# A change to a kernel

A Trainium2 kernel in raw Bass. Each change is traced through the code before it is run; then its result is given, and at the end why.

## The inputs

From the reference program:

~~~python
D_MODEL = 2048
BATCH = 1
SEQ = 256
DEPTH = 2
GRID_W = 64
CTX_LEN = 256
N_MIXERS = 2
N_SSD = (DEPTH + 1) // 2
N_MLA = DEPTH // 2
SSD_EXPAND = 2
D_INNER = SSD_EXPAND * D_MODEL
SSD_HEAD_DIM = 64
SSD_HEADS = D_INNER // SSD_HEAD_DIM
SSD_GROUPS = 8
SSD_STATE = 128
SSD_CONV = 5
SSD_CHUNK = 128
SSD_GN = SSD_GROUPS * SSD_STATE
CONV_CH = D_INNER + 2 * SSD_GN
SSD_IN = 2 * D_INNER + 2 * SSD_GN + 2 * SSD_HEADS
DT_MIN = 1e-3
DT_MAX = 1e-1
MLA_HEADS = 16
Q_RANK = 512
KV_RANK = 512
QK_NOPE = 128
QK_ROPE = 64
V_DIM = 128
MLA_GATE = MLA_HEADS * V_DIM
MLA_IN = Q_RANK + KV_RANK + QK_ROPE + MLA_GATE
ATTN_BLOCK = 128
ROPE_BASE = 10000.0
ALPHA = (2 * DEPTH) ** 0.25
BETA = (8 * DEPTH) ** -0.25
LN_EPS = 1e-5
RMS_EPS = 1e-6
kernel_name = 'hybrid_ssd_mla_deepnorm_prefix'
_drawn_inputs = setup_inputs
def setup_inputs(seed: int = 0) -> dict:
    key = jax.random.key(seed)
    ks = iter(jax.random.split(key, 40))
    def nrm(shape, scale):
        return jax.random.normal(next(ks), shape, jnp.float32) * scale
    def unif(shape, lo, hi):
        return jax.random.uniform(next(ks), shape, jnp.float32, lo, hi)
    dt0 = jnp.exp(unif((N_SSD, 2, SSD_HEADS), math.log(DT_MIN), math.log(DT_MAX)))
    return {
        'x': nrm((BATCH, SEQ, D_MODEL), 1.0),
        'c': nrm((BATCH, D_MODEL), 1.0),
        'ctx': nrm((BATCH, CTX_LEN, D_MODEL), 1.0),
        'c_ctx': nrm((D_MODEL,), 1.0),
        'ada_w': nrm((DEPTH, D_MODEL, 3 * D_MODEL), D_MODEL ** -0.5),
        'ada_b': nrm((DEPTH, 3 * D_MODEL), 0.02),
        'ln_g': 1.0 + nrm((DEPTH, D_MODEL), 0.05),
        'ln_b': nrm((DEPTH, D_MODEL), 0.02),
        'ssd_w_in': nrm((N_SSD, D_MODEL, SSD_IN), D_MODEL ** -0.5),
        'ssd_conv_w': nrm((N_SSD, SSD_CONV, CONV_CH), SSD_CONV ** -0.5),
        'ssd_conv_b': nrm((N_SSD, CONV_CH), 0.02),
        'ssd_dt_bias': dt0 + jnp.log(-jnp.expm1(-dt0)),
        'ssd_a_log': jnp.log(unif((N_SSD, 2, SSD_HEADS), 1.0, 16.0)),
        'ssd_d': 1.0 + nrm((N_SSD, SSD_HEADS), 0.1),
        'ssd_norm_w': 1.0 + nrm((N_SSD, D_INNER), 0.05),
        'ssd_w_out': nrm((N_SSD, D_INNER, D_MODEL), BETA * D_INNER ** -0.5),
        'mla_w_in': nrm((N_MLA, D_MODEL, MLA_IN), D_MODEL ** -0.5),
        'mla_q_norm': 1.0 + nrm((N_MLA, Q_RANK), 0.05),
        'mla_kv_norm': 1.0 + nrm((N_MLA, KV_RANK), 0.05),
        'mla_w_uq': nrm((N_MLA, Q_RANK, MLA_HEADS * (QK_NOPE + QK_ROPE)), Q_RANK ** -0.5),
        'mla_w_ukv': nrm((N_MLA, KV_RANK, MLA_HEADS * (QK_NOPE + V_DIM)), KV_RANK ** -0.5),
        'mla_w_o': nrm((N_MLA, MLA_GATE, D_MODEL), BETA * MLA_GATE ** -0.5),
    }
def setup_inputs(seed=0):
    import zlib
    import numpy as np
    out = dict(_drawn_inputs(seed))
    spreads = {}
    factors = {'ctx': 3.468,
     'ada_b': 5.238,
     'ssd_conv_b': 8.0,
     'ssd_d': 8.0,
     'ssd_norm_w': 5.28,
     'mla_q_norm': 8.0,
     'mla_kv_norm': 8.0}
    for name, (base, spread) in spreads.items():
        noise = np.random.default_rng([zlib.crc32(name.encode()), seed]).standard_normal(out[name].shape)
        drawn = base * np.exp(spread * noise) if base else spread * noise
        out[name] = __import__('jax').numpy.asarray(drawn.astype(out[name].dtype))
    for name, factor in factors.items():
        out[name] = (out[name] * factor).astype(out[name].dtype)
    return out
~~~

## The kernel

This version passes the check below. Parts that the changes do not touch are left out, as marked.

~~~python
from contextlib import ExitStack
import numpy as np
import concourse.bass as bass
from concourse import mybir
F32 = mybir.dt.float32
F32R = mybir.dt.float32r
ALU = mybir.AluOpType
ACT = mybir.ActivationFunctionType
AX = mybir.AxisListType
P = 128
D = 2048
KT = D // P
T = 512
TC = 256
NC = T // P
GROUPS = 8
GT = 4
HG = 8
HD = 64
TAPS = 5
RING = 4
UNIT = 1024
RANK = 512
HEADS = 16
SCALE = (128 + 64) ** -0.5
ALPHA = 4 ** 0.25
LN_EPS = 1e-5
RMS_EPS = 1e-6
DT_UNITS = 2
PROJ_UNITS = 20
WOUT_AT = DT_UNITS + GROUPS * PROJ_UNITS
WOUT_UNITS = 16
EARLY = WOUT_UNITS - 2
EARLY_FROM = 4
MLA_AT = WOUT_AT + 4 * WOUT_UNITS
GATE_UNITS = 32
LATENT_UNITS = 18
HEAD_AT = MLA_AT + GATE_UNITS + LATENT_UNITS
HEAD_UNITS = 7
WO_AT = HEAD_AT + 4 * HEAD_UNITS
WO_UNITS = 8
UNITS = WO_AT + 4 * WO_UNITS
SPLIT_AHEAD = 3
# ... lines 44 to 49 left out
XCM = 4
ADAL = 64
ADA_K = D // GROUPS
ADA_UNITS = 16
ADA_DOTS = 8
CONV_AT = 0
NORM_AT = CONV_AT + GROUPS * 36
ADA0_AT = NORM_AT + 32
ADAL_AT = ADA0_AT + 32
LNG_AT = ADAL_AT + 64
LNB_AT = LNG_AT + 16
QN_AT = LNB_AT + 16
KVN_AT = QN_AT + 4
COND_AT = KVN_AT + 4
PARS = COND_AT + 32
DT_ROW, WST_ROW, ECS_ROW, ETOT_ROW, A_ROW, D_ROW = 0, 8, 16, 24, 32, 40
TAB_ROWS = 41
LINKS_PER_GROUP = 49
STEPS = [(0, 0), (0, 1), (0, 2), (0, 3), (1, 1), (1, 0), (1, 3), (1, 2)]
DIAG = [0, 1, 3, 2]
READS_STATE = [n for n in range(8) if n not in (0, 4)]
MAKES_STATE = [n for n in range(8) if n not in (3, 7)]
SUM_BANK = [3, 6]
SCORE_BANK = [4, 5, 0, 1]
X_BANK = [6, 7, 4, 5]
class Step:
    def __init__(self, eng, sem):
        self.eng, self.sem, self.base, self.n = eng, sem, 0, 0
    def link(self, ins):
        self.n += 1
        ins.then_inc(self.sem, 1)
        self.eng.wait_ge(self.sem, self.base + self.n)
    def enter(self, i, start, per):
        self.base, self.n = i * per + start, 0
    def leave(self, turns, start, per):
        assert self.n == per, f"{self.n} links in a turn"
        self.base, self.n = start + turns * per, 0
def program(nc, hbm):
    with ExitStack() as ctx:
        def sem(name):
            return ctx.enter_context(nc.semaphore(name))
        place = [-(-nc.sbuf_base // 32) * 32]
        def sb(name, shape, dtype=F32):
            t = nc.alloc_sbuf_tensor_at(name, [P] + shape, dtype, offset=place[0])
            place[0] += int(np.prod(shape)) * 4
            place[0] = -(-place[0] // 32) * 32
            assert place[0] <= nc.sbuf_usable_end, (name, place[0])
            return t
# ... lines 98 to 110 left out
        stat = sb("stat", [64])
# ... lines 112 to 127 left out
        xbc = sb("xbc", [6, T])
# ... lines 129 to 154 left out
        r_x = sb("r_x", [2, D])
# ... lines 156 to 190 left out
        rows1 = sb("rows1", [2, D])
        bn_out = sb("bn_out", [2, 24])
        ps = ctx.enter_context(nc.psum_tensor("ps", [P, 8, T], F32))
# ... lines 194 to 200 left out
        hi_ready, lo_ready, w_used = sem("hi_ready"), sem("lo_ready"), sem("w_used")
# ... lines 202 to 213 left out
        conv_done, silu_done = sem("conv_done"), sem("silu_done")
# ... lines 215 to 242 left out
        hq_act, hq_dve = sem("hq_act"), sem("hq_dve")
        qrot_full, qr_ready = sem("qrot_full"), sem("qr_ready")
        s_full, max_ready, p_ready, p_scaled = (
            sem("s_full"), sem("max_ready"), sem("p_ready"), sem("p_scaled"))
        pt_full, pt_ready, o_full, o_taken, ogh_ready, ogl_ready = (
            sem("pt_full"), sem("pt_ready"), sem("o_full"), sem("o_taken"),
            sem("ogh_ready"), sem("ogl_ready"))
        out_taken, rows1_loaded, fvar_ready, froot_ready, out_ready, stored = (
            sem("out_taken"), sem("rows1_loaded"), sem("fvar_ready"), sem("froot_ready"),
            sem("out_ready"), sem("stored"))
        dve_step = sem("dve_step")
# ... lines 254 to 256 left out
            def load_unit(s, slot, first=False):
                if not first:
                    sp.wait_ge(lo_ready, s - RING + 1)
                sp.dma_start(raw[:, slot, :], hbm["stream"][s]).then_inc(raw_loaded[slot], 16)
# ... lines 261 to 290 left out
            def load_ada(g, n):
                for u in (2 * n, 2 * n + 1):
                    if u >= 2:
                        sp.wait_ge(ada_used, g * ADA_UNITS * ADA_DOTS + (u - 1) * ADA_DOTS)
                    elif not isinstance(g, int) or g > 0:
                        sp.wait_ge(ada_used, g * ADA_UNITS * ADA_DOTS + (u - 1) * ADA_DOTS)
                    sp.dma_start(ada[:, u % 2], hbm["ada"][g * ADA_UNITS + u]).then_inc(ada_loaded[u % 2], 16)
            def load_cond(g):
                if not isinstance(g, int) or g > 0:
                    sp.wait_ge(ada_used, g * ADA_UNITS * ADA_DOTS)
                sp.dma_start(condg[:], hbm["cond_groups"][g].to_broadcast([P, 2, ADA_K])).then_inc(condg_loaded, 16)
            def load_group(g):
                for j in range(PROJ_UNITS):
                    load_unit(DT_UNITS + PROJ_UNITS * (g + 1) + j, (DT_UNITS + j) % RING)
                    if j == 6:
                        load_cond(g)
                    if j % 2 == 0 and j >= 8:
                        load_ada(g, j // 2 - 4)
                load_ada(g, 6)
                load_ada(g, 7)
# ... lines 311 to 353 left out
        def _(pool):
            def low(s, slot):
                pool.wait_ge(hi_ready, s + 1)
                nc.gpsimd.tensor_tensor(w_lo[:, slot], raw[:, slot], w_hi[:, slot].bitcast(F32),
                                        ALU.subtract).then_inc(lo_ready, 1)
            def low_u(layer, buffers):
                for k in range(KT):
                    pool.wait_ge(uhi_ready, layer * KT + k + 1)
                    nc.gpsimd.tensor_tensor(u_lo[:, k], buffers[:, k % 2], u_hi[:, k].bitcast(F32),
                                            ALU.subtract).then_inc(u_ready, 1)
            ahead = DT_UNITS + PROJ_UNITS + SPLIT_AHEAD
            for s in range(ahead):
                if s == DT_UNITS:
                    low_u(0, utmp0)
                low(s, s % RING)
            def group(g, proj):
                for j in range(PROJ_UNITS):
                    if 2 <= j < 2 + NC:
                        c = j - 2
                        pool.wait_ge(xtok_ready, g * NC + NC)
                        pool.wait_ge(yt_full, g * GT)
                        pool.wait_ge(slice_ready, g + 1)
                        heads = lambda ap: ap.rearrange("p (h d) -> p h d", h=HG)
                        nc.gpsimd.tensor_tensor(heads(y[:, c]), heads(xtok[:, c]), gt[:, D_ROW, :].unsqueeze(
                            2).to_broadcast([P, HG, HD]), ALU.mult).then_inc(dx_ready, 1)
                    h, odd = divmod(j, 2)
                    if odd and h < 8:
                        c = DIAG[h // 2]
                        pool.wait_ge(slice_ready, g + 1)
                        pool.wait_ge(seg_full, g * 8 + h)
                        for n, a in enumerate((a_hi, a_lo)):
                            for d in range(2):
                                heads = a[:, 2 * c + d, h % 2 * 4:h % 2 * 4 + 4].bitcast(F32)
                                ins = nc.gpsimd.tensor_tensor(
                                    am[:, n, d], tri[:, d].bitcast(F32).unsqueeze(1).to_broadcast([P, 4, P]),
                                    heads.unsqueeze(2).to_broadcast([P, 4, P]), ALU.mult)
                        ins.then_inc(am_ready, 1)
                    if proj:
                        low(g * PROJ_UNITS + (ahead + j), (ahead + j) % RING)
                    elif 0 <= j - EARLY_FROM < EARLY:
                        s = WOUT_AT + SPLIT_AHEAD + j - EARLY_FROM
                        low(s, s % RING)
            pool.wait_ge(consts_ready, 1)
            group(0, True)
            with pool.Fori(1, GROUPS - 1) as i:
                group(i, True)
            group(GROUPS - 1, False)
            at = WOUT_AT + SPLIT_AHEAD + EARLY
            end = MLA_AT + SPLIT_AHEAD
            with pool.Fori(0, (end - at) // RING) as i:
                for q in range(RING):
                    low(i * RING + (at + q), (at + q) % RING)
            for s in range(end - (end - at) % RING, end):
                low(s, s % RING)
            low_u(1, utmp1)
            with pool.Fori(0, (UNITS - end) // RING) as i:
                for q in range(RING):
                    low(i * RING + (end + q), (end + q) % RING)
            for s in range(UNITS - (UNITS - end) % RING, UNITS):
                low(s, s % RING)
        @block.scalar
        def _(act):
            def split_high(s, slot, turn=None, first=False):
                act.wait_ge(raw_loaded[slot], 16 * turn)
                if not first:
                    act.wait_ge(w_used, s - RING + 1)
                nc.scalar.activation(w_hi[:, slot], raw[:, slot], ACT.Copy).then_inc(hi_ready, 1)
            def split_at(base, off, n):
                s = base + off
                split_high(s if n is None else n * RING + s, s % RING,
                           turn=(s // RING + 1) if n is None else n + (s // RING + 1),
                           first=n is None and s < RING)
            act.wait_ge(par_loaded, 16)
            nc.scalar.activation(cond[:], par[:, COND_AT:COND_AT + 32].rearrange("p (k v) -> p k v", v=2),
                                 ACT.Silu).then_inc(cond_ready, 1)
            act.wait_ge(cond_loaded, 16)
            nc.scalar.activation(cond_rows[:], cond_rows[:], ACT.Silu).then_inc(cond_ready, 1)
            for s in range(DT_UNITS):
                split_at(0, s, None)
# ... lines 433 to 451 left out
            def evac_tile(g, t):
                act.wait_ge(w_used, DT_UNITS + PROJ_UNITS * g + 2 * t + 2)
                if not (isinstance(g, int) and g == 0 and t < 2):
                    act.wait_ge(conv_done, 6 * g + t - 1)
                else:
                    act.wait_ge(pads_clear, 1)
                nc.scalar.activation(pad[:, t % 2, :, 2:2 + TC],
                                     ps[:, t % 4].rearrange("p (s n) -> p s n", s=2),
                                     ACT.Copy).then_inc(tile_evac, 1)
                act.wait_ge(tile_evac, 10 * g + t + 1)
                act.wait_ge(taps_ready, g + 1)
                if not (isinstance(g, int) and g == 0):
                    act.wait_ge(silu_done, 6 * g)
                    act.wait_ge(xt_full, NC * g)
                    act.wait_ge(bt_full, g)
                    act.wait_ge(cbs_ready, g)
                nc.scalar.activation(xbc[:, t].rearrange("p (s n) -> p s n", s=2), pad[:, t % 2, :, 0:TC],
                                     ACT.Identity, scale=convg[:, 5 * t:5 * t + 1],
                                     bias=convg[:, 30 + t:31 + t]).then_inc(tap_ready, 1)
            def silu_tiles(g):
                for t in range(6):
                    act.wait_ge(conv_done, 6 * g + t + 1)
                    nc.scalar.activation(xbc[:, t], xbc[:, t], ACT.Silu).then_inc(silu_done, 1)
            def silu_z(g):
                for c in range(NC):
                    act.wait_ge(w_used, DT_UNITS + PROJ_UNITS * (g + 1))
                    nc.scalar.activation(sz[:, c], ps[:, c], ACT.Silu).then_inc(tile_evac, 1)
            for j in range(PROJ_UNITS):
                split_at(DT_UNITS, j + SPLIT_AHEAD, None)
                if j % 2 == 0 and 2 <= j < 14:
                    evac_tile(0, j // 2 - 1)
                if j == 5:
                    act.wait_ge(cs_diff, 1)
                    nc.scalar.activation(tab[:, ECS_ROW:ECS_ROW + 8].rearrange("p r h -> p (r h)"), ps[:, 5], ACT.Exp).then_inc(cs_exp, 1)
                    nc.scalar.activation(tab[:, ETOT_ROW:ETOT_ROW + 8].rearrange("p r h -> p (r h)"), ps[:, 6], ACT.Exp).then_inc(cs_exp, 1)
                    nc.scalar.activation(xw[:], xw[:], ACT.Exp).then_inc(cs_exp, 1)
            silu_tiles(0)
            silu_z(0)
            def y_high(u):
                u = u % WOUT_UNITS
                nc.scalar.activation(yr_hi[:, u % 2], y_all[:, 2 * u:2 * u + 2], ACT.Copy).then_inc(yhi_ready, 1)
            def group(g, proj):
                for j in range(PROJ_UNITS):
                    if not proj and j == EARLY_FROM - 1:
                        act.wait_ge(bt_full, GROUPS)
                        act.wait_ge(cbs_ready, GROUPS)
                        act.wait_ge(y_loaded[0], 16)
                        y_high(0)
                    if not proj and 0 <= j - EARLY_FROM < EARLY:
                        u = j - EARLY_FROM
                        s = WOUT_AT + u + SPLIT_AHEAD
                        split_high(s, s % RING, turn=s // RING + 1)
# ... lines 504 to 506 left out
                    if proj:
                        s = DT_UNITS + PROJ_UNITS + j + SPLIT_AHEAD
                        act.wait_ge(raw_loaded[s % RING], 16 * (s // RING + 1) + g * 16 * (PROJ_UNITS // RING))
                        act.wait_ge(w_used, g * PROJ_UNITS + (s - RING + 1))
                        nc.scalar.activation(w_hi[:, s % RING], raw[:, s % RING], ACT.Copy).then_inc(hi_ready, 1)
                        if j % 2 == 0 and 2 <= j < 14:
# ... lines 513 to 517 left out
                            act.wait_ge(gated, NC * g)
                            nc.scalar.activation(xtok[:, c], ps[:, X_BANK[c]], ACT.Copy).then_inc(xtok_ready, 1)
                    if j == 2:
                        act.wait_ge(bt_full, g + 1)
                        act.wait_ge(st_full, 6 * g)
                        nc.scalar.activation(btok[:].rearrange("p c n -> p (c n)"), ps[:, 6], ACT.Copy).then_inc(btok_ready, 1)
                    if j == 3:
                        act.wait_ge(condg_loaded, 16 * g + 16)
                        nc.scalar.activation(condg[:], condg[:], ACT.Silu).then_inc(condg_ready, 1)
                    if j % 2 == 0 and 2 <= j < 18:
                        h = j // 2 - 1
                        act.wait_ge(seg_full, 8 * g + h + 1)
                        act.wait_ge(yd_full, 8 * g + max(h - 1, 0))
                        nc.scalar.activation(em[:, h % 2].rearrange("p a n -> p (a n)"), ps[:, 4 + h % 2],
                                             ACT.Exp).then_inc(decay_ready, 1)
                    if j in (13, 15, 17, 19):
                        m = (j - 13) // 2
                        c = STEPS[4 + m][1]
                        act.wait_ge(gated, NC * g + m + 1)
                        nc.scalar.activation(sz[:, c], y[:, c], ACT.Square,
                                             accum_out=stat[:, c:c + 1]).then_inc(sq_done, 1)
                act.wait_ge(var_ready, g + 1)
                nc.scalar.activation(stat[:, 8:12], stat[:, 4:8], ACT.Sqrt).then_inc(root_ready, 1)
                if proj:
                    silu_tiles(g + 1)
                    silu_z(g + 1)
                for k in range(GT):
                    act.wait_ge(yt_full, GT * g + k + 1)
                    dst = y_t[:, k] if proj else y_all[:, GT * g + k]
                    nc.scalar.activation(dst, ps[:, 4 + k], ACT.Copy, scale=normg[:, k:k + 1]).then_inc(yt_evac, 1)
                if proj:
                    act.wait_ge(yt_evac, GT * g + GT)
                    act.dma_start(hbm["y"][g], y_t[:]).then_inc(y_spilled, 16)
            group(0, True)
            with act.Fori(1, GROUPS - 1) as i:
                group(i, True)
            group(GROUPS - 1, False)
            act.wait_ge(yt_evac, GT * GROUPS)
            y_high(EARLY)
            for b in range(4):
# ... lines 558 to 568 left out
            act.wait_ge(lnvar_ready, 1)
            nc.scalar.activation(stat[:, 20:24], stat[:, 16:20], ACT.Sqrt).then_inc(lnroot_ready, 1)
            for k in range(KT):
                act.wait_ge(utmp_ready, k + 1)
                nc.scalar.activation(u_hi[:, k], utmp1[:, k % 2], ACT.Copy).then_inc(uhi_ready, 1)
            with act.Fori(0, 4) as i:
                for t in range(4):
                    for half in range(2):
                        s = MLA_AT + 2 * t + half + SPLIT_AHEAD
                        split_high(i * 8 + s, s % RING, turn=i * 2 + (s // RING + 1))
                    act.wait_ge(w_used, i * 8 + (MLA_AT + 2 * t + 2))
                    nc.scalar.activation(gates[:, bass.ds(i * 4 + t, 1), :].rearrange("p a n -> p (a n)"),
                                         ps[:, t, 0:TC], ACT.Silu).then_inc(gt_taken, 1)
            lat = MLA_AT + GATE_UNITS
            for j in range(LATENT_UNITS):
                s = lat + j + SPLIT_AHEAD
                split_high(s, s % RING, turn=s // RING + 1)
                if j % 2 == 1:
                    t = j // 2
                    act.wait_ge(w_used, lat + j + 1)
                    if t == 0:
                        act.wait_ge(x1_ready, 1)
# ... lines 591 to 610 left out
            for b in range(4):
                for j in range(HEAD_UNITS):
                    s = HEAD_AT + b * HEAD_UNITS + j + SPLIT_AHEAD
                    split_high(s, s % RING, turn=s // RING + 1)
                    if j < 2:
                        act.wait_ge(w_used, s - SPLIT_AHEAD + 1)
                        act.wait_ge(s_full, 8 * b)
                        nc.scalar.activation(qn[:, 2 * j:2 * j + 2].rearrange("p a n -> p (a n)"), ps[:, j], ACT.Copy).then_inc(hq_act, 1)
                    if j in (3, 4):
                        act.wait_ge(w_used, s - SPLIT_AHEAD + 1)
                        for n in range(2):
                            nc.scalar.activation(kn[:, 2 * (j - 3) + n], ps[:, 3 + 2 * (j - 3) + n], ACT.Copy).then_inc(hq_act, 1)
                act.wait_ge(w_used, HEAD_AT + HEAD_UNITS * (b + 1))
                act.wait_ge(o_full, 4 * b)
                for n in range(2):
                    nc.scalar.activation(v[:, n], ps[:, n], ACT.Copy).then_inc(hq_act, 1)
                def exp_scores(n):
                    m = 8 * b + n
                    act.wait_ge(max_ready, m + 1)
                    if m >= 2:
                        act.wait_ge(pt_full, m - 1)
                    nc.scalar.activation(prob[:, n % 2], ps[:, SCORE_BANK[n % 4]], ACT.Exp, bias=stat[:, 32 + n:33 + n],
                                         scale=SCALE, accum_out=stat[:, 40 + n:41 + n]).then_inc(p_ready, 1)
                def gated_high(hh):
                    act.wait_ge(o_taken, 4 * b + hh + 1)
                    nc.scalar.activation(og_hi[:, 4 * b + hh], sq[:, hh % 2, 0:TC], ACT.Copy).then_inc(ogh_ready, 1)
# ... lines 637 to 647 left out
            act.wait_ge(fvar_ready, 1)
            nc.scalar.activation(stat[:, 28:30], stat[:, 24:26], ACT.Sqrt).then_inc(froot_ready, 1)
        @block.vector
        def _(dve):
# ... lines 652 to 685 left out
            def modulate(k, dst, src, scale, shift):
                if k >= 2:
                    dve.wait_ge(u_ready, KT + k - 1)
                for s in range(2):
                    ins = vec.tensor_scalar(dst[:, s * TC:s * TC + TC], src[:, s * TC:s * TC + TC],
                                            scale[:, s:s + 1], shift[:, s:s + 1], ALU.mult, ALU.add)
                    if s == 0:
                        link(ins)
                return ins.then_inc(utmp_ready, 1)
# ... lines 695 to 697 left out
            def conv_weights(g_next):
                if isinstance(g_next, int):
                    src = par[:, CONV_AT + 36 * g_next:CONV_AT + 36 * g_next + 36]
                else:
                    src = par[:, bass.ds(g_next * 36 + CONV_AT, 36)]
                if not isinstance(g_next, int) or g_next > 0:
                    dve.wait_ge(tap_ready, 6 * g_next)
                vec.tensor_copy(convg[:], src).then_inc(taps_ready, 1)
                dve.wait_ge(taps_ready, g_next + 1)
# ... lines 707 to 738 left out
            def conv(g, t):
                out = xbc[:, t].rearrange("p (s n) -> p s n", s=2)
                dve.wait_ge(tap_ready, 6 * g + t + 1)
                for j in range(1, TAPS):
                    ins = vec.scalar_tensor_tensor(out=out, in0=pad[:, t % 2, :, j:j + TC],
                                                   scalar=convg[:, 5 * t + j:5 * t + j + 1], in1=out,
                                                   op0=ALU.mult, op1=ALU.add)
                    if j < TAPS - 1:
                        link(ins)
                ins.then_inc(conv_done, 1)
            for t in range(6):
                conv(0, t)
            def y_low(count, u):
                dve.wait_ge(yhi_ready, count)
                u = u % WOUT_UNITS
                vec.tensor_tensor(yr_lo[:, u % 2], y_all[:, 2 * u:2 * u + 2], yr_hi[:, u % 2].bitcast(F32),
                                  ALU.subtract).then_inc(ylo_ready, 1)
            def group(g, proj):
# ... lines 757 to 781 left out
                def state_x(n):
                    d, c = STEPS[n]
                    dve.wait_ge(st_full, 6 * g + len([m for m in MAKES_STATE if m < n]))
                    vec.tensor_tensor(heads(xw[:]), heads(xtok[:, c]), per_head(WST_ROW + 2 * c + d),
                                      ALU.mult).then_inc(xw_ready, 1)
# ... lines 787 to 857 left out
                vec.tensor_scalar(stat[:, 4:8], stat[:, 0:4], 1.0 / T, RMS_EPS, ALU.mult,
                                  ALU.add).then_inc(var_ready, 1)
                dve.wait_ge(root_ready, g + 1)
                link(vec.reciprocal(stat[:, 12:16], stat[:, 8:12]))
# ... lines 862 to 864 left out
                ada_share(7)
                vec.tensor_tensor(modl[:], modl[:], part[:], ALU.add).then_inc(ada_taken, 1)
            group(0, True)
            start = step.base + step.n
# ... lines 869 to 878 left out
            def add_block(block, bank):
                col = bass.ds(block * T, T)
                for c in range(NC):
                    dve.wait_ge(w_used, block * WOUT_UNITS + (WOUT_AT + WOUT_UNITS))
                    link(vec.tensor_tensor(wtmp[:, c % 2], ps[:, bank + c], gate0[:, c // 2, col], ALU.mult))
                    rows = (r_c if c < 2 else r_x)[:, c % 2, col]
                    vec.scalar_tensor_tensor(out=rows, in0=rows, scalar=ALPHA, in1=wtmp[:, c % 2],
                                             op0=ALU.mult, op1=ALU.add).then_inc(wo_taken, 1)
            def block_stats(block):
                for c in range(NC):
                    dve.wait_ge(wo_taken, block * NC + (c + 1))
                    ins = vec.bn_stats(bn[:, c, bass.ds(block * 6, 6)],
                                       (r_c if c < 2 else r_x)[:, c % 2, bass.ds(block * T, T)])
                link(ins)
# ... lines 893 to 913 left out
            def normalise(stats, n, var_sem, root_sem, at):
                for c in range(n):
                    link(vec.bn_aggr(stat[:, 48 + 2 * c:50 + 2 * c], stats[:, c]))
                    ins = vec.tensor_scalar(stat[:, at + c:at + c + 1], stat[:, 49 + 2 * c:50 + 2 * c], LN_EPS, None, ALU.add)
                ins.then_inc(var_sem, 1)
                dve.wait_ge(root_sem, 1)
                link(vec.reciprocal(stat[:, 56:56 + n], stat[:, at + 4:at + 4 + n]))
# ... lines 921 to 923 left out
            for c in range(4):
                vec.tensor_scalar(rows[c], rows[c], stat[:, 48 + 2 * c:49 + 2 * c], stat[:, 56 + c:57 + c],
                                  ALU.subtract, ALU.mult).then_inc(ln_ready, 1)
            link(vec.tensor_scalar(us[:], modl[:, 32:48], 1.0, None, ALU.add))
            link(vec.tensor_tensor(ub[:], us[:], par[:, LNB_AT:LNB_AT + 16].unsqueeze(2).to_broadcast([P, KT, 2]), ALU.mult))
# ... lines 929 to 942 left out
            for m in range(2):
                n = (TC, T)[m]
                dve.wait_ge(sq_used, 4 * m + 4)
                vec.tensor_scalar(rsd[:, m, 0:n], ps[:, SUM_BANK[m], 0:n], 1.0 / RANK, RMS_EPS, ALU.mult,
                                  ALU.add).then_inc(msv_ready, 1)
            for m in range(2):
                n = (TC, T)[m]
# ... lines 950 to 956 left out
                                             op1=ALU.mult).then_inc(cn_ready, 1)
                for t in range(4):
                    hi, lo = ((cq_hi, cq_lo), (ckv_hi, ckv_lo))[m]
                    dve.wait_ge(chi_ready, 4 * m + t + 1)
                    vec.tensor_tensor(lo[:, t], (cq, ckv)[m][:, t], hi[:, t].bitcast(F32),
                                      ALU.subtract).then_inc(clo_ready, 1)
            dve.wait_ge(krot_full, 1)
            dve.wait_ge(trig_loaded, 16)
            vec.tensor_tensor(sq[:, 0, 0:TC], ps[:, 7, 0:TC], trig[:, 1], ALU.mult)
            link(vec.tensor_tensor(kr[:, TC:T], kr[:, TC:T], trig[:, 0], ALU.mult))
            vec.tensor_tensor(kr[:, TC:T], kr[:, TC:T], sq[:, 0, 0:TC], ALU.add).then_inc(kr_ready, 1)
            for b in range(4):
                dve.wait_ge(w_used, HEAD_AT + HEAD_UNITS * b + 3)
                dve.wait_ge(s_full, 8 * b)
                vec.tensor_copy(qr[:].rearrange("p a n -> p (a n)"), ps[:, 2]).then_inc(hq_dve, 1)
                dve.wait_ge(w_used, HEAD_AT + HEAD_UNITS * (b + 1))
                dve.wait_ge(o_full, 4 * b)
                for n in range(2):
                    vec.tensor_copy(v[:, 2 + n], ps[:, 2 + n]).then_inc(hq_dve, 1)
                dve.wait_ge(qrot_full, b + 1)
                dve.wait_ge(hq_dve, 3 * b + 1)
                both = lambda ap: ap.unsqueeze(1).to_broadcast([P, 2, TC])
                vec.tensor_tensor(qrt[:], ps[:, 7].rearrange("p (a n) -> p a n", a=2), both(trig[:, 1]), ALU.mult)
                link(vec.tensor_tensor(qr[:], qr[:], both(trig[:, 0]), ALU.mult))
                vec.tensor_tensor(qr[:], qr[:], qrt[:], ALU.add).then_inc(qr_ready, 1)
                def max_scores(n):
                    m = 8 * b + n
                    dve.wait_ge(s_full, m + 1)
                    link(vec.reduce_max(stat[:, 32 + n:33 + n], ps[:, SCORE_BANK[n % 4]], AX.X))
                    vec.tensor_scalar(stat[:, 32 + n:33 + n], stat[:, 32 + n:33 + n], -SCALE, None,
                                      ALU.mult).then_inc(max_ready, 1)
                def scale_probs(n):
                    m = 8 * b + n
                    dve.wait_ge(p_ready, m + 1)
                    link(vec.reciprocal(stat[:, 40 + n:41 + n], stat[:, 40 + n:41 + n]))
                    vec.tensor_scalar(prob[:, n % 2], prob[:, n % 2], stat[:, 40 + n:41 + n], None,
                                      ALU.mult).then_inc(p_scaled, 1)
                def take_transposed(n):
                    m = 8 * b + n
                    dve.wait_ge(pt_full, m + 1)
                    if n % 2 == 0 and m >= 2:
                        dve.wait_ge(o_full, m // 2)
                    vec.tensor_copy(prob_t[:, :, n % 2 * P:n % 2 * P + P],
                                    ps[:, 6].rearrange("p (k q) -> p k q", k=4)).then_inc(pt_ready, 1)
                def gate_output(hh):
                    hd = 4 * b + hh
                    dve.wait_ge(o_full, hd + 1)
                    if hd >= 2:
                        dve.wait_ge(ogl_ready, hd - 1)
                    vec.tensor_tensor(sq[:, hh % 2, 0:TC], ps[:, 7, 0:TC], gates[:, hd], ALU.mult).then_inc(o_taken, 1)
                    dve.wait_ge(ogh_ready, hd + 1)
                    vec.tensor_tensor(og_lo[:, hd], sq[:, hh % 2, 0:TC], og_hi[:, hd].bitcast(F32),
                                      ALU.subtract).then_inc(ogl_ready, 1)
                max_scores(0)
                for n in range(8):
# ... lines 1012 to 1019 left out
            dve.wait_ge(x1_ready, 1)
            vec.memset(stat[:, 63:64], 0.0).then_inc(out_taken, 4)
            for nb in range(4):
                for c in range(2):
                    dve.wait_ge(w_used, WO_AT + WO_UNITS * (nb + 1))
                    cols = slice(nb * T, nb * T + T)
                    link(vec.tensor_tensor(sq[:, c], ps[:, 2 * (nb % 2) + c], gate1[:, cols], ALU.mult))
                    ins = vec.scalar_tensor_tensor(out=r_x[:, c, cols], in0=r_x[:, c, cols], scalar=ALPHA,
                                                   in1=sq[:, c], op0=ALU.mult, op1=ALU.add)
                    ins.then_inc(out_taken, 1)
                for c in range(2):
                    dve.wait_ge(out_taken, 4 + 2 * nb + c + 1)
                    ins = vec.bn_stats(bn_out[:, c, 6 * nb:6 * nb + 6], r_x[:, c, cols])
                link(ins)
            normalise(bn_out, 2, fvar_ready, froot_ready, 24)
            dve.wait_ge(rows1_loaded, 32)
            for c in range(2):
                link(vec.tensor_scalar(r_x[:, c], r_x[:, c], stat[:, 48 + 2 * c:49 + 2 * c],
                                       stat[:, 56 + c:57 + c], ALU.subtract, ALU.mult))
                link(vec.tensor_tensor(r_x[:, c], r_x[:, c], rows1[:, 0], ALU.mult))
                vec.tensor_tensor(r_x[:, c], r_x[:, c], rows1[:, 1], ALU.add).then_inc(out_ready, 1)
        @block.tensor
        def _(pe):
            mm = nc.tensor.matmul
            def product(out, lhs, rhs, first, last):
                mm(out, lhs[0], rhs[0], start=first, stop=False)
                mm(out, lhs[0], rhs[1], start=False, stop=False)
                return mm(out, lhs[1], rhs[0], start=False, stop=last)
            def weights(slot, cols):
                view = lambda w: w[:, slot].rearrange("p (k n) -> p k n", n=cols)
                return view(w_hi), view(w_lo)
            pe.wait_ge(cond_ready, 1)
            for n in range(ADA0 + 2 * ADA0_LAG):
                if n in ADA0_ON_PE:
                    m = ADA0_ON_PE.index(n)
                    pe.wait_ge(ada0_loaded[n % ADA0_RING], 16 * (n // ADA0_RING + 1))
# ... lines 1056 to 1062 left out
                if n % 2 == 1 and kt >= 0:
# ... lines 1064 to 1071 left out
                    if k == 7:
                        ins.then_inc(w_used, 1)
            def project(g, j):
                pe.wait_ge(lo_ready, PROJ_UNITS * g + (DT_UNITS + j + 1))
# ... lines 1076 to 1088 left out
                else:
# ... lines 1090 to 1093 left out
                    for c in range(NC):
                        for k in range(2):
                            kt = 2 * u + k
                            cols = slice(c * P, c * P + P)
                            ins = product(ps[:, c], (u_hi[:, kt, cols], u_lo[:, kt, cols]),
                                          (w[0][:, k], w[1][:, k]), kt == 0, kt == KT - 1)
                ins.then_inc(w_used, 1)
            for j in range(PROJ_UNITS):
                project(0, j)
# ... lines 1103 to 1111 left out
            def scan(g, j):
                if j == 1:
                    pe.wait_ge(silu_done, 6 * g + 6)
                    for c in range(NC):
                        if c == 0:
# ... lines 1117 to 1222 left out
            with pe.Fori(0, 4) as i:
                for t in range(4):
                    if t == 2:
                        pe.wait_ge(gt_taken, i * 4 + 1)
                    for half in range(2):
# ... lines 1228 to 1230 left out
                        for k in range(8):
# ... lines 1232 to 1234 left out
                            ins = product(ps[:, t, 0:TC], (w[0][:, k], w[1][:, k]),
                                          (u_hi[:, kt, TC:T], u_lo[:, kt, TC:T]), kt == 0, kt == KT - 1)
                        ins.then_inc(w_used, 1)
                pe.wait_ge(gt_taken, i * 4 + 2)
            def sum_squares(t):
                m, q = divmod(t, 4)
                n = (TC, T)[m]
                pe.wait_ge(sq_ready, t + 1)
                mm(ps[:, SUM_BANK[m], 0:n], ones[:], sq[:, t % 2, 0:n], start=(q == 0), stop=(q == 3)).then_inc(sq_used, 1)
# ... lines 1244 to 1249 left out
            for j in range(LATENT_UNITS):
# ... lines 1251 to 1262 left out
                for k in range(8):
                    kt = half * 8 + k
                    ins = product(out, (w[0][:, k], w[1][:, k]), (u_hi[:, kt, lo:T], u_lo[:, kt, lo:T]),
                                  kt == 0, kt == KT - 1)
                ins.then_inc(w_used, 1)
                if half == 1 and t >= 1:
                    sum_squares(t - 1)
# ... lines 1270 to 1272 left out
            for b in range(4):
                at = HEAD_AT + HEAD_UNITS * b
                for j in range(HEAD_UNITS):
                    s = at + j
                    pe.wait_ge(lo_ready, s + 1)
                    if j == 0:
                        pe.wait_ge(clo_ready, 4)
                        pe.wait_ge(hq_act, 8 * b)
                        pe.wait_ge(p_ready, 8 * b)
                        pe.wait_ge(hq_dve, 3 * b)
                        pe.wait_ge(lat_taken, 8)
                    if j == 3:
# ... lines 1285 to 1287 left out
                    if j == 5:
                        pe.wait_ge(hq_act, 8 * b + 4)
                        pe.wait_ge(hq_dve, 3 * b + 1)
                    if j < 5:
                        w = weights(s % RING, 2 * P)
# ... lines 1293 to 1299 left out
                    else:
                        w = weights(s % RING, T)
                        for c in range(NC):
                            cols = slice(c * P, c * P + P)
                            for k in range(2):
                                kt = 2 * (j - 5) + k
                                ins = product(ps[:, c], (ckv_hi[:, kt, cols], ckv_lo[:, kt, cols]),
                                              (w[0][:, k], w[1][:, k]), kt == 0, kt == 3)
                    ins.then_inc(w_used, 1)
                    if j == 4:
                        pe.wait_ge(hq_dve, 3 * b + 1)
                        pe.wait_ge(o_taken, 4 * b)
                        if b == 0:
                            pe.wait_ge(kr_ready, 1)
                        mm(ps[:, 7], rot[:], qr[:].rearrange("p a n -> p (a n)"), start=True,
                           stop=True).then_inc(qrot_full, 1)
                def scores(n):
                    hh, qt = divmod(n, 2)
                    if n == 0:
                        pe.wait_ge(hq_act, 8 * b + 6)
                        pe.wait_ge(qr_ready, b + 1)
                        pe.wait_ge(hq_act, 8 * b + 8)
                    if n >= 4:
                        pe.wait_ge(p_ready, 8 * b + n - 3)
                    q = slice(qt * P, qt * P + P)
                    half = slice(64 * (hh % 2), 64 * (hh % 2) + 64)
                    mm(ps[:, SCORE_BANK[n % 4]], qn[:, hh, q], kn[:, hh], start=True, stop=False)
                    mm(ps[:, SCORE_BANK[n % 4]], qr[half, hh // 2, q], kr[half, :], start=False, stop=True).then_inc(s_full, 1)
                def transpose_probs(n):
                    pe.wait_ge(p_scaled, 8 * b + n + 1)
                    pe.wait_ge(pt_ready, 8 * b + n)
                    for c in range(NC):
                        ins = nc.tensor.transpose(ps[:, 6, c * P:c * P + P], prob[:, n % 2, c * P:c * P + P], ident[:])
                    ins.then_inc(pt_full, 1)
                def head_output(hh):
                    pe.wait_ge(pt_ready, 8 * b + 2 * hh + 2)
                    pe.wait_ge(o_taken, 4 * b + hh)
                    pe.wait_ge(hq_act, 8 * b + 8)
                    pe.wait_ge(hq_dve, 3 * b + 3)
                    for c in range(NC):
                        ins = mm(ps[:, 7, 0:TC], v[:, c, hh * P:hh * P + P], prob_t[:, c], start=(c == 0), stop=(c == 3))
                    ins.then_inc(o_full, 1)
                scores(0)
                scores(1)
# ... lines 1344 to 1350 left out
            with pe.Fori(0, 2) as i:
                for b in range(2):
                    pe.wait_ge(out_taken, i * 4 + (2 * b + 2))
                    for u in range(WO_UNITS):
# ... lines 1355 to 1357 left out
                        for c in range(2):
                            cols = slice(c * P, c * P + P)
                            for k in range(2):
                                kt = 2 * u + k
                                ins = product(ps[:, 2 * b + c], (og_hi[:, kt, cols], og_lo[:, kt, cols]),
                                              (w[0][:, k], w[1][:, k]), kt == 0, kt == KT - 1)
                        ins.then_inc(w_used, 1)
def _constants():
    eye = np.eye(P, dtype=np.float32)
# ... lines 1367 to 1382 left out
def _stationary(w, cols, k_per_unit):
    k, n = w.shape
    w = w.reshape(k // (P * k_per_unit), k_per_unit, P, n // cols, cols)
    return w.transpose(3, 0, 2, 1, 4).reshape(-1, P, k_per_unit * cols)
def _layout(inp):
    def a(name):
        return np.asarray(inp[name])
# ... lines 1390 to 1421 left out
    def tiles(vec):
        return vec.reshape(-1, P).T
# ... lines 1424 to 1445 left out
def kernel(**inputs):
    import concourse.bacc as bacc
    from concourse.bass_utils import run_bass_kernel_spmd
    nc = bacc.Bacc("TRN2", target_bir_lowering=False, num_devices=1)
    arrays = {f"in_{k}": np.ascontiguousarray(v) for k, v in _layout(inputs).items()}
    hbm = {k[3:]: nc.dram_tensor(k, v.shape, F32, kind="ExternalInput").ap() for k, v in arrays.items()}
    hbm["y"] = nc.dram_tensor("inner_rows", (GROUPS, P, GT, T), F32, kind="Internal").ap()
    hbm["out"] = nc.dram_tensor("out", (1, TC, D), F32, kind="ExternalOutput").ap()
    program(nc, hbm)
    r = run_bass_kernel_spmd(nc, [arrays], core_ids=[0])
    return r.results[0]["out"]
~~~

## The check

Each version is built for the chip and then run in the instruction-level simulator with its race detector on. The run must end, and the outputs must be finite and agree with the reference within bounds. A version can fail by a data race, a semaphore race, a deadlock, NaN or inf, wrong values, a read of memory that it has not written, or a refusal by the build. The simulator fills memory that was never written with NaN and refuses most reads of bytes that still belong to an earlier tile.

## Change 1, to the kernel above

~~~diff
--- before.py
+++ after.py
@@ -468,10 +468,9 @@
                 nc.scalar.activation(xbc[:, t].rearrange("p (s n) -> p s n", s=2), pad[:, t % 2, :, 0:TC],
                                      ACT.Identity, scale=convg[:, 5 * t:5 * t + 1],
                                      bias=convg[:, 30 + t:31 + t]).then_inc(tap_ready, 1)
-            def silu_tiles(g):
-                for t in range(6):
-                    act.wait_ge(conv_done, 6 * g + t + 1)
-                    nc.scalar.activation(xbc[:, t], xbc[:, t], ACT.Silu).then_inc(silu_done, 1)
+            def silu_tile(g, t):
+                act.wait_ge(conv_done, 6 * g + t + 1)
+                nc.scalar.activation(xbc[:, t], xbc[:, t], ACT.Silu).then_inc(silu_done, 1)
             def silu_z(g):
                 for c in range(NC):
                     act.wait_ge(w_used, DT_UNITS + PROJ_UNITS * (g + 1))
@@ -485,7 +484,8 @@
                     nc.scalar.activation(tab[:, ECS_ROW:ECS_ROW + 8].rearrange("p r h -> p (r h)"), ps[:, 5], ACT.Exp).then_inc(cs_exp, 1)
                     nc.scalar.activation(tab[:, ETOT_ROW:ETOT_ROW + 8].rearrange("p r h -> p (r h)"), ps[:, 6], ACT.Exp).then_inc(cs_exp, 1)
                     nc.scalar.activation(xw[:], xw[:], ACT.Exp).then_inc(cs_exp, 1)
-            silu_tiles(0)
+            for t in range(6):
+                silu_tile(0, t)
             silu_z(0)
             def y_high(u):
                 u = u % WOUT_UNITS
@@ -530,6 +530,8 @@
                         act.wait_ge(yd_full, 8 * g + max(h - 1, 0))
                         nc.scalar.activation(em[:, h % 2].rearrange("p a n -> p (a n)"), ps[:, 4 + h % 2],
                                              ACT.Exp).then_inc(decay_ready, 1)
+                    if proj and j % 2 == 0 and j >= 8:
+                        silu_tile(g + 1, j // 2 - 4)
                     if j in (13, 15, 17, 19):
                         m = (j - 13) // 2
                         c = STEPS[4 + m][1]
@@ -539,7 +541,6 @@
                 act.wait_ge(var_ready, g + 1)
                 nc.scalar.activation(stat[:, 8:12], stat[:, 4:8], ACT.Sqrt).then_inc(root_ready, 1)
                 if proj:
-                    silu_tiles(g + 1)
                     silu_z(g + 1)
                 for k in range(GT):
                     act.wait_ge(yt_full, GT * g + k + 1)
@@ -969,16 +970,16 @@
                 dve.wait_ge(w_used, HEAD_AT + HEAD_UNITS * b + 3)
                 dve.wait_ge(s_full, 8 * b)
                 vec.tensor_copy(qr[:].rearrange("p a n -> p (a n)"), ps[:, 2]).then_inc(hq_dve, 1)
-                dve.wait_ge(w_used, HEAD_AT + HEAD_UNITS * (b + 1))
-                dve.wait_ge(o_full, 4 * b)
-                for n in range(2):
-                    vec.tensor_copy(v[:, 2 + n], ps[:, 2 + n]).then_inc(hq_dve, 1)
                 dve.wait_ge(qrot_full, b + 1)
                 dve.wait_ge(hq_dve, 3 * b + 1)
                 both = lambda ap: ap.unsqueeze(1).to_broadcast([P, 2, TC])
                 vec.tensor_tensor(qrt[:], ps[:, 7].rearrange("p (a n) -> p a n", a=2), both(trig[:, 1]), ALU.mult)
                 link(vec.tensor_tensor(qr[:], qr[:], both(trig[:, 0]), ALU.mult))
                 vec.tensor_tensor(qr[:], qr[:], qrt[:], ALU.add).then_inc(qr_ready, 1)
+                dve.wait_ge(w_used, HEAD_AT + HEAD_UNITS * (b + 1))
+                dve.wait_ge(o_full, 4 * b)
+                for n in range(2):
+                    vec.tensor_copy(v[:, 2 + n], ps[:, 2 + n]).then_inc(hq_dve, 1)
                 def max_scores(n):
                     m = 8 * b + n
                     dve.wait_ge(s_full, m + 1)
@@ -1034,10 +1035,10 @@
             normalise(bn_out, 2, fvar_ready, froot_ready, 24)
             dve.wait_ge(rows1_loaded, 32)
             for c in range(2):
-                link(vec.tensor_scalar(r_x[:, c], r_x[:, c], stat[:, 48 + 2 * c:49 + 2 * c],
-                                       stat[:, 56 + c:57 + c], ALU.subtract, ALU.mult))
-                link(vec.tensor_tensor(r_x[:, c], r_x[:, c], rows1[:, 0], ALU.mult))
-                vec.tensor_tensor(r_x[:, c], r_x[:, c], rows1[:, 1], ALU.add).then_inc(out_ready, 1)
+                link(vec.scalar_tensor_tensor(out=r_x[:, c], in0=r_x[:, c], scalar=stat[:, 48 + 2 * c:49 + 2 * c],
+                                              in1=rows1[:, 0], op0=ALU.subtract, op1=ALU.mult))
+                vec.scalar_tensor_tensor(out=r_x[:, c], in0=r_x[:, c], scalar=stat[:, 56 + c:57 + c],
+                                         in1=rows1[:, 1], op0=ALU.mult, op1=ALU.add).then_inc(out_ready, 1)
         @block.tensor
         def _(pe):
             mm = nc.tensor.matmul
@@ -1318,6 +1319,7 @@
                     if n == 0:
                         pe.wait_ge(hq_act, 8 * b + 6)
                         pe.wait_ge(qr_ready, b + 1)
+                    if n == 2:
                         pe.wait_ge(hq_act, 8 * b + 8)
                     if n >= 4:
                         pe.wait_ge(p_ready, 8 * b + n - 3)
~~~

### Trace

1. Hunks in order.
 - ACT: `silu_tiles(g)` becomes `silu_tile(g, t)`. It touches `xbc[:, t]`, `conv_done` and `silu_done`.
 - ACT prologue: six calls `silu_tile(0, t)`.
 - ACT `group`: `silu_tile(g + 1, j // 2 - 4)` at even j from 8 to 18, if `proj`; the block after the `Sqrt` goes.
 - DVE head loop: the two `v[:, 2 + n]` copies (banks 2, 3) move behind the rotary work (bank 7, `qr`, `qrt`, `qr_ready`).
 - DVE tail: three ops per row tile become two `scalar_tensor_tensor` on `r_x`, `rows1`, `stat`; one `link` fewer per c.
 - PE `scores`: the wait `hq_act >= 8b + 8` moves from n == 0 to n == 2.

2. Silu counts. At j = 8, 10, ..., 18 the index is 0, 1, ..., 5, so each group still gives six `silu_done` increments. Prologue: 6. Group 0 adds tiles of group 1 (total 12); group 6 takes the total to 48. Group 7 has `proj` False and adds none. PE's `silu_done >= 6 * g + 6` wants 48 at g = 7, which agrees. ACT is the only incrementer.

3. Does the earlier Silu overwrite anything still read? `xbc[:, t]` of group g + 1 is first written by the tap activation in `evac_tile`, which waits `silu_done >= 6 * g`, `xt_full >= NC * g`, `bt_full >= g` and `cbs_ready >= g` with its argument g + 1, that is, for the old group's consumers. `silu_tile` then waits `conv_done >= 6 * (g + 1) + t + 1`, an increment on the last tap of `conv`, itself behind `tap_ready`. So the in-place Silu follows the tile's last DVE write. The `pad` buffer is not touched.

4. Can ACT block on a conv that DVE reaches only after later ACT work? The call to `evac_tile` in the group loop is left out; the range `2 <= j < 14` suggests tile j // 2 - 1. On that reading `evac_tile(g + 1, t)` for t >= 2 already waits `conv_done >= 6 * (g + 1) + t - 1`, meaning conv t - 2.
 - j = 8: evacuating tile 3 needs conv 1; Silu 0 asks for less.
 - j = 10: needs conv 2; Silu 1 asks for less.
 - j = 12: needs conv 3; Silu 2 asks for less.
 - j = 14: Silu 3 needs conv 3, already met.
 - j = 16 and 18: Silu 4 and 5 need convs 4 and 5, new at these places.

5. Those last two, by hand. Their inputs exist: tile 5 is evacuated and tapped at j = 12. At j = 16 ACT has issued all eight decays, since h = j // 2 - 1 = 7 stands before the new call, and the weight split of that j stands earlier too. What ACT has not issued at j = 18 is the Square of j = 19, the `Sqrt`, `silu_z` and the `yt` evacuations. A cycle would need DVE to place conv 4 behind the Square of j = 17 or conv 5 behind that of j = 19. The printed consumer in that region is the variance step, `vec.tensor_scalar(stat[:, 4:8], stat[:, 0:4], ...)`. Where DVE's `group` calls `conv` is left out, so this cannot be proved. Printed lines show no such dependence, but the question stays as residual risk.

6. Does ACT lose an ordering when the old Silu block goes? `silu_z` writes `sz[:, c]`, which the Squares also write, and reads banks 0 to 3. It has its own wait, `w_used >= DT_UNITS + PROJ_UNITS * (g + 1)`, and still follows `var_ready >= g + 1`. The Trainium skill's ScalarE queue is strict FIFO; the printed variance step consumes the Squares' `accum_out`, though its `sq_done` wait is in left-out lines. `tile_evac` keeps ten increments per group, because Silu of a tile never added to it.

7. Could PE, seeing `silu_done` sooner, overwrite a bank? The old Silu stood before the `yt_evac` copies of the same group, so it never ordered reads of banks 4 to 7 by those copies. It did follow `var_ready`. PE's own `yt` work for the earlier group needs y rows normalised after `root_ready`, and comes earlier in PE's program as far as the printed structure goes; `scan` is partly left out.

8. Head block, DVE order, b = 0. DVE copies `qr` (`hq_dve` = 1), then waits `qrot_full >= 1`. PE issues the `rot` matmul after unit j = 4, behind `hq_dve >= 1`, `o_taken >= 0` and `kr_ready >= 1`; all are produced earlier on DVE. Neither it nor j = 5 needs the v copies: j = 5 asks `hq_dve >= 3b + 1`. So the rotation ends, `qr_ready` = 1, and the copies follow at `w_used >= HEAD_AT + 7`. For b = 3, `hq_dve` goes 10, 11, 12, against waits for 10 and 12. No cycle appears.

9. `qr_ready` formerly implied that DVE's v copies were over. Who could lean on that? `head_output` waits `hq_dve >= 3 * b + 3` itself. The next block's j == 0 waits `hq_dve >= 3 * b`, which for b + 1 is the same total. Scores use banks 4, 5, 0, 1 and transposes bank 6, so banks 2 and 3 stay unwritten while DVE copies them. The copies' wait `o_full >= 4 * b` protects the old `v`. Bank 7 is read for `qrt` before `qr_ready`, and `head_output` lies behind scores that waited for it.

10. PE `scores`. ACT's `hq_act` order in a block is 2 for `qn`, 4 for `kn`, 2 for `v`. At 8b + 6 the `kn` copies out of banks 3 to 6 have ended, so n = 0 (bank 4) and n = 1 (bank 5) are free and `qn`, `kn` are ready. Banks 0 and 1, still being copied to `v`, are first written by n = 2 and n = 3; `if n == 2: pe.wait_ge(hq_act, 8 * b + 8)` stands ahead of both. ACT's copies wait only for `w_used` of unit 6 and `o_full >= 4 * b`, which PE passes before `scores(2)`. Readers of banks 4 and 5 from the last block are covered by `p_ready >= 8 * b` at j == 0.

11. Final normalisation. Old: ((x - mean) * rstd) * rows1[0] + rows1[1]. New: ((x - mean) * rows1[0]) * rstd + rows1[1]; equal up to rounding. Operands are fp32 SBUF, `[P, 2048]` against `[P, 2048]`, with `[P, 1]` pointer scalars, all starting at partition 0, so the skill's quadrant hazard for two-input VectorE ops does not arise. The first op is linked before the second reads it; the reciprocal is linked in `normalise`; `rows1_loaded >= 32` precedes both. `out_ready` still counts two. The fewer links are outside any loop whose `leave` asserts a count.

12. Weighing: every printed path closes. The riskiest new access is the score write to banks 0 and 1 beside ACT's v copies, closed by the `hq_act >= 8 * b + 8` wait at n == 2. The remaining doubt is a deadlock through the left-out placement of convs 4 and 5, then a race in left-out scan lines. The forecast is a pass.

Verdict before the run: it passes the check (chance of passing: 87 in 100).

### Result

The version passed the check.

## Why change 1 passed

A near version failed with a data race:

~~~text
RaceCondition: Single-core race (core 0)
READ(qr_118) without proper synchronization with prior op WRITE(qr_118) which is DVE instruction #2513, but this READ is only synchronized with DVE instructions through #2510.
Prior Instruction I-5941 : DVE TensorTensor wait:S[dve_step]>=503 out=[dt.float32@qr_118_set:[[512, 128], [1, 512]]] in=[dt.float32@qr_118_set:[[512, 128], [1, 512]], dt.float32@qrt_119_set:[[512, 128], [1, 512]]] op=AluOpType.add  update:S[qr_ready]++1
[cut]
~~~

From that version to this one:

~~~diff
--- before.py
+++ after.py
@@ -1319,7 +1319,7 @@
                     if n == 0:
                         pe.wait_ge(hq_act, 8 * b + 6)
+                        pe.wait_ge(qr_ready, b + 1)
                     if n == 2:
                         pe.wait_ge(hq_act, 8 * b + 8)
-                        pe.wait_ge(qr_ready, b + 1)
                     if n >= 4:
                         pe.wait_ge(p_ready, 8 * b + n - 3)
~~~

The change most easily breaks at the split wait block in `scores`. Only banks 0 and 1, first written at n = 2 and n = 3, need the full `hq_act` count; n = 0 and n = 1 use banks 4 and 5, so `hq_act >= 8 * b + 8` may move to n == 2. But `scores(0)` already reads `qr[half, hh // 2, q]`, so `pe.wait_ge(qr_ready, b + 1)` must stay under `if n == 0:`, and it does.

The near version put that line under `if n == 2:`. Its message names DVE #2513, I-5941, the add with `update:S[qr_ready]++1`, as the write that a read of `qr` did not wait for, being ordered only through #2510. The code puts three DVE instructions after the `qr` copy: the `qrt` multiply, the `qr` multiply and the add. So #2510 is likely that copy, which PE awaits through `hq_dve >= 3 * b + 1`, and the unordered read is likely the second matmul of `scores(0)` or `scores(1)`; the reader is not named in the printed part. `hq_act` counts ACT copies only and cannot stand in.

The rule comes from the code and the message: the wait on a producer must precede its first reader. The engines are unsynchronized, so a data dependency across engines needs such a wait.

On a chip. No chip run of this version is shown, and a pass in the simulator leaves that open.

The trace in hindsight. No conclusion here is false, but the list in step 5 of what ACT has not issued at j = 18 is short: the weight split of j = 19 and the `y` spill also come later. Steps 8 to 10 decided the case: rotation without a cycle, `hq_dve` totals of 10 and 12 at b = 3, and banks 0 and 1 first written at n = 2 and n = 3; these recount. Step 10 says "`qn`, `kn` are ready" at n = 0 and leaves out `qr`; step 9 only touches it with "scores that waited for it". The guard that the near version broke is therefore not argued out, and step 12 ranked the bank write as riskiest instead. Steps 4, 5 and 7 rested on left-out lines of `group`, the evacuation call and `scan`; the pass settles, in the simulator, the doubted cycle through convs 4 and 5 and the doubted race.

To carry over. When a block of waits at the first of several calls is split so that some move to a later call, list each operand the earlier calls read and the banks they write, and check that the wait for each producer still stands before the first of them.
